# A change to a kernel

A Trainium2 kernel in Tile. Each change is traced through the code before it is run; then its result is given, and at the end why.

## The inputs

From the reference program:

~~~python
D_MODEL = 1024
BATCH = 1
SEQ = 1024
DEPTH = 1
DEC_BATCH = 8
DEC_SEQ = 1
PAST_LEN = 8192
PAGE_SIZE = 128
D_MIX = D_MODEL
GROUP_W = D_MIX // 4
S5_CH = 16
S5_GROUPS = GROUP_W // S5_CH
S5_P = 64
SSD_HEADDIM = 64
SSD_HEADS = GROUP_W // SSD_HEADDIM
SSD_NGROUPS = 2
SSD_N = 64
SSD_CONV = 4
SSD_XBC = GROUP_W + 2 * SSD_NGROUPS * SSD_N
SSD_CHUNK = 64
HG_EXPAND = 64
HG_HEADS = GROUP_W // HG_EXPAND
HG_DV = GROUP_W // HG_HEADS
LB_FLOOR = 1e-30
GLA_HEADS = 4
GLA_DK = GROUP_W // 2 // GLA_HEADS
GLA_DV = GROUP_W // GLA_HEADS
GLA_RANK = 16
GLA_TAU = 16.0
VEC_CHUNK = 32
D_FF = 4 * D_MODEL
EPS = 1e-6
SPLITS = (GROUP_W,
          GROUP_W, SSD_XBC, SSD_HEADS,
          HG_HEADS * HG_EXPAND, HG_HEADS * HG_EXPAND, HG_HEADS * HG_DV, GROUP_W,
          GLA_HEADS * GLA_DK, GLA_HEADS * GLA_DK, GLA_HEADS * GLA_DV, GROUP_W, GLA_RANK)
N_IN = sum(SPLITS)
SPLIT_POINTS = tuple(int(v) for v in np.cumsum(SPLITS)[:-1])
_first_inputs = setup_inputs
~~~

The reference program's inputs, by name, type and shape:

~~~text
x_prompt: float32 [1, 1024, 1024]
x_sample: float32 [8, 1, 1024]
state_s5_re: float32 [1, 8, 16, 64]
state_s5_im: float32 [1, 8, 16, 64]
state_ssd_conv: float32 [1, 8, 3, 512]
state_ssd: float32 [1, 8, 4, 64, 64]
state_hgrn: float32 [1, 8, 4, 64, 64]
state_gla: float32 [1, 8, 4, 32, 64]
norm_mix_g: float32 [1, 1024]
w_in: float32 [1, 1024, 2836]
s5_lam_re: float32 [1, 16, 64]
s5_lam_im: float32 [1, 16, 64]
s5_log_dt: float32 [1, 16]
s5_b_re: float32 [1, 16, 64, 16]
s5_b_im: float32 [1, 16, 64, 16]
s5_c_re: float32 [1, 16, 16, 64]
s5_c_im: float32 [1, 16, 16, 64]
s5_d: float32 [1, 256]
s5_w_glu: float32 [1, 256, 256]
s5_b_glu: float32 [1, 256]
ssd_conv_w: float32 [1, 4, 512]
ssd_conv_b: float32 [1, 512]
ssd_dt_bias: float32 [1, 4]
ssd_a_log: float32 [1, 4]
ssd_d: float32 [1, 4]
ssd_norm_g: float32 [1, 256]
hg_lb_logits: float32 [1, 256]
hg_norm_g: float32 [1, 256]
gla_w_gk2: float32 [1, 16, 128]
gla_b_gk: float32 [1, 128]
gla_norm_g: float32 [1, 64]
w_out: float32 [1, 1024, 1024]
norm_mlp_g: float32 [1, 1024]
w_up: float32 [1, 1024, 4096]
w_down: float32 [1, 4096, 1024]
norm_final_g: float32 [1024]
~~~

## The kernel

This version passes the check below. Parts that the changes do not touch are left out, as marked.

~~~python
import math
from contextlib import ExitStack
import numpy as np
import concourse.bass as bass
import concourse.tile as tile
from concourse import mybir
F32 = mybir.dt.float32
F32R = mybir.dt.float32r
I32 = mybir.dt.int32
AF = mybir.ActivationFunctionType
OP = mybir.AluOpType
T = 1032
TP = 1024
NS = 8
HW = [512, 520]
H0 = [0, 512]
CK = [[(0, 512)], [(0, 260), (260, 520)]]
WM = 520
EPS = 1e-6
MAGIC = 12582912.0
IN_TILES = {
    'u0': 'u', 'u1': 'u',
# ... lines 23 to 32 left out
IN_ORDER = ['u0', 'u1', 'hi0', 'hi1', 'hf0', 'hf1', 'hq0', 'hq1', 'gk0', 'gq0', 'gv0', 'gv1',
            'x0', 'x1', 'x2', 'x3', 'hg0', 'hg1', 'gg0', 'gg1', 'z0', 'z1']
S5_PERM = np.arange(256).reshape(8, 2, 16).transpose(1, 2, 0).reshape(256)
def _layout(items):
    d, o = {}, 0
    for n, w in items:
        d[n] = (o, w)
        o += w
    return d, o
PRM, NPRM = _layout([('g1', 8), ('g2', 8), ('gf', 8), ('cw', 16), ('cb', 4), ('dtb', 4), ('alog', 4),
# ... lines 43 to 45 left out
CST, NCST = _layout([('ident', 128), ('tri', 128), ('mneg', 128), ('o1024', 128), ('bo64', 128), ('o256', 128),
# ... lines 47 to 49 left out
    def put(n, v):
        o, w = CST[n]
        c[:, o:o + w] = v
# ... lines 53 to 71 left out
    def __init__(self, tc, off):
        self.tc, self.off = tc, off
    def __enter__(self):
        self.tc.cur_priority += self.off
    def __exit__(self, *a):
        self.tc.cur_priority -= self.off
def width(ap):
    return int(np.prod(ap.shape[1:]))
class Kern:
    def __init__(self, tc, ctx, I, O):
        self.tc, self.nc, self.ctx, self.I, self.O = tc, tc.nc, ctx, I, O
        self.uid = 0
        self.pe = self.lat = self.dlat = 0.0
    def first(self):
        return Prio(self.tc, -1000000)
    def n(self, s):
        self.uid += 1
        return f"{s}_{self.uid}"
    def b(self, shape, name='t'):
        pool, tag, nb = self.here[:3]
        return pool.tile([128] + list(shape), F32, tag='b' + tag, name=self.n(name), bufs=nb)
    def q8(self, shape, name='t'):
        pool, tag = self.here[:2]
        return pool.tile([128] + list(shape), F32, tag='q' + tag, name=self.n(name), bufs=2)
    def sm(self, shape, tag, dt=F32, bufs=1):
        return self.smp.tile([128] + list(shape), dt, tag=tag, name=self.n(tag), bufs=bufs)
    def px(self, name='px'):
        tags = self.here[3]
        tags.append(tags.pop(0))
        return self.ps.tile([128, 512], F32, tag=tags[0], name=self.n(name), bufs=2)
    def pm(self, name='pm'):
        return self.ps.tile([128, 512], F32, tag='pm', name=self.n(name), bufs=4)
    def prm(self, n):
        o, w = PRM[n]
        return self.PR[:, o:o + w]
    def p5(self, n):
        o, w = PS5[n]
        return self.P5[:, o:o + w]
    def cst(self, n):
        o, w = CST[n]
        return self.CS[:, o:o + w]
    def act(self, out, in_, f=AF.Copy, **k):
        self.lat += 250 + width(out) / 1.2
        return self.nc.scalar.activation(out, in_, f, **k)
    def dve(self, out):
        self.lat += 90 + width(out) / 0.96
    def tt(self, out, a, b_, op=OP.mult):
        self.dve(out)
        return self.nc.vector.tensor_tensor(out, a, b_, op)
    def ts(self, out, a, s1, s2=None, op0=OP.mult, op1=None):
        self.dve(out)
        if s2 is None:
            return self.nc.vector.tensor_scalar(out, a, s1, None, op0=op0)
        return self.nc.vector.tensor_scalar(out, a, s1, s2, op0=op0, op1=op1)
    def stt(self, out, a, s, b_, op0, op1):
        self.dve(out)
        return self.nc.vector.scalar_tensor_tensor(out, a, s, b_, op0=op0, op1=op1)
    def cp(self, out, a):
        self.dve(out)
        return self.nc.vector.tensor_copy(out, a)
    def after(self, inst, other):
        self.tc.add_manual_dep(inst.ins, other.ins.name, mybir.DependencyInfo(mybir.DependencyClass.NoSync, mybir.DependencyReason.DATA),
                               reason='order')
    def mm(self, out, l, r, start=True, stop=True, token=None):
        n, m = width(r), width(l)
        if l.dtype == F32R:
            self.pe += n / 2.4
        elif m > 64:
            self.pe += 426 if n < 128 else 1.7 * n
        else:
            self.pe += max(80, 1.05 * n) if m > 32 else max(34, 0.58 * n)
        i = self.nc.tensor.matmul(out, l, r, start=start, stop=stop)
        if token:
            self.tc.stamp_issue_order_token(i.ins, token)
        return i
    def dma(self, out, in_):
        self.dlat = 3200
        return self.nc.sync.dma_start(out, in_)
    def tr(self, out, in_, k=128, base=0):
        self.pe += 109
        o = CST['ident'][0]
        return self.nc.tensor.transpose(out, in_, self.CS[base:base + k, o + base:o + base + k])
    def split(self, hi, lo, x):
        self.act(hi, x)
        self.tt(lo, x, hi.bitcast(F32), OP.subtract)
    def mixed(self, hf, k, x):
        w = HW[hf]
        if 'dbg' in self.O:
            self.dma(self.O['dbg'][k, :, H0[hf]:H0[hf] + w], x[:, :w])
        if self.M[hf] is None:
            self.dma(self.MX[hf][k], x[:, :w])
            self.stored[hf].append(k)
        else:
            self.mix_split(hf, k, x)
    def mix_split(self, hf, k, x):
        M, w = self.M[hf], HW[hf]
        self.split(M[:, k, :w], M[:, 8 + k, :w], x[:, :w])
    def mix_load(self, hf, ks):
        w = HW[hf]
        for k in ks:
            x = self.mp.tile([128, WM], F32, tag='b', name=self.n('mx'), bufs=13)
            self.dma(x[:, :w], self.MX[hf][k])
            self.mix_split(hf, k, x)
    def wprep(self, src, off=-1000000, parts=1, pool=None, pin=False):
        with Prio(self.tc, off):
            pool, nb = (pool, 4) if pool else (self.wp, 2)
            raw = pool.tile([128, 1024], F32, tag='raw', name=self.n('raw'), bufs=2)
            hi = pool.tile([128, 1024], F32R, tag='hi', name=self.n('hi'), bufs=nb)
            lo = pool.tile([128, 1024], F32R, tag='lo', name=self.n('lo'), bufs=nb)
# ... lines 181 to 187 left out
    def mm3(self, hf, ps, whi, wlo, xhi, xlo, start, stop):
        for a, (w, x) in enumerate(((whi, xhi), (whi, xlo), (wlo, xhi))):
            for p, (c0, c1) in zip(ps, CK[hf]):
                self.mm(p[:, :c1 - c0], w, x[:, c0:c1], start=start and a == 0, stop=stop and a == 2)
    def rstd(self, out, ssq, newton=True):
        self.act(out, ssq, AF.Ln, bias=self.epsb)
        self.act(out, out, AF.Exp, scale=-0.5)
        if newton:
            n = out.shape[-1]
            t = self.sp.tile([128, 512], F32, tag='nw', name=self.n('nw'), bufs=1)[:, :n]
            self.tt(t, out, out)
            self.stt(t, ssq, EPS, t, OP.add, OP.mult)
            self.ts(t, t, -0.5, 1.5, OP.mult, OP.add)
            self.last = self.tt(out, out, t)
# ... lines 202 to 249 left out
    def wait(self):
        return self.lat * 1.5 + self.dlat + 400
    def need(self, hf, *names):
        return lambda: self.done[hf].issuperset(names)
    def setup(self):
        tc, nc, ctx = self.tc, self.nc, self.ctx
        pool = lambda n, **k: ctx.enter_context(tc.tile_pool(name=n, bufs=1, **k))
        self.cpool = pool("cp")
        self.wp = pool("wp")
# ... lines 259 to 262 left out
        self.PR = self.cpool.tile([128, NPRM], F32, name='PR')
        self.CS = self.cpool.tile([128, NCST], F32, name='CS')
        self.MK = self.cpool.tile([128, 80], I32, name='MK')
        with Prio(tc, -4000000):
            nc.sync.dma_start(self.PR, self.I['prm'])
            self.wdl = self.cpool.tile([128, 8, 32], F32, name='wdl')
            nc.sync.dma_start(self.wdl, self.I['w_dl'])
            self.tt(self.wdl, self.wdl, self.prm('g1')[:, :, None].to_broadcast([128, 8, 32]))
        self.epsb = self.cpool.tile([128, 1], F32, name='epsb')
        nc.vector.memset(self.epsb, EPS)
        self.PJ = [{n: self.dp.tile([64, 1024] if n in ('u0', 'u1') else [128, w], F32, name=f'pj{n}{h}') for n in IN_ORDER}
                   for h, w in enumerate(HW)]
        self.XD = [[self.dp.tile([128, w], F32, name=f'xd{h}{n}') for n in range(8)] for h, w in enumerate(HW)]
        self.MX = [[self.dp.tile([128, w], F32, name=f'mx{h}{n}') for n in range(8)] for h, w in enumerate(HW)]
        self.PJS = [self.dp.tile([128, NS], F32, name=f'pjs{s}') for s in range(2)]
        self.rpool = None
        self.steps = [None, None]
        self.stored, self.pdl, self.DL, self.dld = [[], []], [None, None], [None, None], [None, None]
        self.X, self.M, self.done = [None, None], [None, None], [set(), set()]
    def slab(self, name):
        return self.hp.tile([128, 16, WM], F32R, tag='H', name=self.n(name), bufs=1)
    def right(self, name):
        if self.rpool is not None:
            self.rpool.close()
        self.rpool = ExitStack()
        return self.rpool.enter_context(self.tc.tile_pool(name=name, bufs=1, reuse_waits='tile', side='right'))
    def slab_right(self, name):
        return self.right(name).tile([128, 16, WM], F32R, name=name)
    def rows(self, name):
        return self.hp.tile([128, WM], F32, tag='R', name=self.n(name), bufs=2)
    def prep_x(self, hf):
# ... lines 294 to 296 left out
        for k in range(8):
            if hf:
                x, sq = (self.sp.tile([128, WM], F32, tag='io', name=self.n(n), bufs=4)[:, :w] for n in ('x', 'sq'))
# ... lines 300 to 312 left out
            if k == 0:
                dl = self.ps.tile([128, 512], F32, tag='py', name=self.n('dl'), bufs=2)
# ... lines 315 to 319 left out
    def spill_dl(self, hf, R):
        w, dl = HW[hf], self.smp.tile([128, 136], F32, name=f'dl{hf}')
        for j in range(4):
            r, c1 = slice(32 * j, 32 * j + 32), w if j == 3 else 128 * j + 128
            self.tt(dl[r, :c1 - 128 * j], self.pdl[hf][r, :c1 - 128 * j], R[r, 128 * j:c1])
        nc = self.nc
        self.DL[hf], self.dld[hf] = dl, self.dp.tile([128, 136], F32, name=f'dld{hf}')
        nc.gpsimd.dma_start(self.dld[hf][:, :128], dl[:, :128])
        if hf:
            nc.gpsimd.dma_start(self.dld[hf][96:112, 128:136], dl[96:112, 128:136])
        self.done[hf].add('dl')
    def sum_rows(self, hf, ps, x, start, stop):
        for p, (c0, c1) in zip(ps, CK[hf]):
            self.mm(p[:, :c1 - c0], self.cst('o1024'), x[:, c0:c1], start, stop)
    def row_factors(self, hf, ps):
        R = self.rows('R')
        for p, (c0, c1) in zip(ps, CK[hf]):
            self.rstd(R[:, c0:c1], p[:, :c1 - c0])
        return R
    def square_factors(self, hf, ssq):
        ps = [self.px() for _ in CK[hf]]
        self.sum_rows(hf, ps, ssq, True, True)
        with self.first():
            return self.row_factors(hf, ps)
    def product(self, hf, wt, Hs, ks=range(8)):
        hi, lo = wt
        ps = [self.pm() for _ in CK[hf]]
        w = HW[hf]
        for k in ks:
            s = slice(k * 128, (k + 1) * 128)
            self.mm3(hf, ps, hi[:, s], lo[:, s], Hs[:, k, :w], Hs[:, 8 + k, :w], k == ks[0], k == ks[-1])
            yield
        return [(p[:, :c1 - c0], c0, c1) for p, (c0, c1) in zip(ps, CK[hf])]
    def inproj(self, hf):
        Hs, pend = self.X[hf], []
        ssq = self.sp.tile([128, WM], F32, tag='ssq', name=self.n('ssq'), bufs=1) if hf == 0 else None
        pr = [self.ps.tile([128, 512], F32, tag='py', name='pr', bufs=2)] if hf == 0 else None
        for i, name in enumerate(IN_ORDER):
# ... lines 358 to 370 left out
            wt = self.W0.pop(0) if self.W0 else self.wprep(self.I['w_in'][i])
            ps = yield from self.product(hf, wt, Hs)
            if i == 1 and hf == 0:
                self.sum_rows(hf, pr, self.sq0, True, True)
                with self.first():
                    self.R0 = self.row_factors(hf, pr)
                    self.R0_ins = self.last
                    self.spill_dl(0, self.R0)
                self.done[0].add('R0')
            pend.append((name, ps))
            if hf or i >= 2:
# ... lines 382 to 385 left out
    def spill(self, hf, R, name, ps):
        nc, w = self.nc, HW[hf]
        e = self.sp.tile([128, WM], F32, tag='io', name=self.n('ev'), bufs=4)
# ... lines 389 to 402 left out
        else:
# ... lines 404 to 407 left out
            nc.gpsimd.dma_start(self.PJ[hf][name], e[:, :w])
        self.done[hf].add(name)
    def get(self, hf, name):
        t = self.b([WM], name)
        self.dma(t[:, :HW[hf]], self.PJ[hf][name])
        return t
    def s5_setup(self):
        nc, P = self.nc, self.p5
        s5 = self.s5p
        self.P5 = s5.tile([128, NPS5], F32, name='P5')
        with Prio(self.tc, -1500000):
            for t, n in ((self.CS, 'cst'), (self.P5, 'ps5'), (self.MK, 'msk')):
                nc.sync.dma_start(t, self.I[n])
        w = 8
        g = lambda n: self.sm([w], 's5' + n)
        dt_, ar, th = g('a'), g('b'), g('c')
        self.aexp(dt_, P('ldt'), w)
# ... lines 425 to 445 left out
        self.L = L = s5.tile([128, 2, 8, 5], F32, name='Lpow')
# ... lines 447 to 482 left out
        def cmul(ore, oim, a_re, a_im, b_re, b_im, t1, t2, neg_im=False):
            self.tt(t1, a_re, b_re)
            self.tt(t2, a_im, b_im)
            self.tt(ore, t1, t2, OP.subtract)
            self.tt(t1, a_re, b_im)
            self.tt(t2, a_im, b_re)
            if neg_im:
                self.stt(oim, t1, -1.0, t2, OP.mult, OP.subtract)
            else:
                self.tt(oim, t1, t2, OP.add)
# ... lines 493 to 496 left out
        W = self.q8([2, 8, 128], 'W')
        self.Q = s5.tile([128, 2, 8, 128], F32, name='Q')
        wr, wi = self.b([8, 4, 16], 'wr'), self.b([8, 4, 16], 'wi')
        for dst, p0, step, br, bi, neg in ((W, 3, -1, bb[:, 0], bb[:, 1], False), (self.Q, 1, 1, v3('Cre'), v3('Cim'), True)):
# ... lines 501 to 505 left out
            for s in range(2):
                r = slice(64 * s, 64 * s + 64)
                for ri, x in ((0, wr), (1, wi)):
                    self.cp(dst[r, ri, :, 64 * s:64 * s + 64], x[r].rearrange("p g j c -> p g (j c)"))
        yield self.need(0, 'R0')
        p0, p1, p2 = g('s'), g('t'), g('u')
        self.ts(p0, th, 4.0 / (2 * math.pi))
# ... lines 513 to 532 left out
        self.sn, self.cs = s5.tile([128, 8, 128], F32, name='sn'), s5.tile([128, 8, 128], F32, name='cs')
# ... lines 534 to 538 left out
        self.m4 = s5.tile([128, 8], F32, name='m4')
        self.ts(a4, ar, 4.0)
        self.aexp(self.m4, a4, w)
        self.G = s5.tile([128, 2, 8, 128], F32, name='G')
# ... lines 543 to 559 left out
        Kd = self.dp.tile([2, 16, 8, 7, 16], F32, name='Kd')
# ... lines 561 to 568 left out
        self.TT = s5.tile([128, 8, 128], F32, name='TT')
# ... lines 570 to 576 left out
        self.hc = s5.tile([128, 2, 8], F32, name='hc')
        self.hl = s5.tile([128, 2, 8], F32, name='hl')
        nc.vector.memset(self.hl, 0.0)
        nc.vector.memset(self.hc, 0.0)
    def s5(self, hf):
        nc = self.nc
        ns = 8 * hf
        N = 128 + ns
        yd = self.dp.tile([128, 8, N], F32, name=f'yd{hf}')
        yield self.need(hf, 'u0', 'u1')
        U = self.q8([8, 128 + 2 * ns], 'U')
        if hf:
# ... lines 589 to 596 left out
        Y = self.q8([8, N], 'Y')
# ... lines 598 to 711 left out
    def vtok(self, v):
        V = self.b([4, 128], 'V')
        p = self.px()
        for c in range(4):
            self.tr(p[:, c * 128:(c + 1) * 128], v[:, c * 128:(c + 1) * 128])
        self.act(V, p.rearrange("p (a b) -> p a b", a=4))
        return V
    def srows(self, vs):
        p = self.px()
        for i in range(2):
            self.tr(p[:8, i * 128:(i + 1) * 128], vs[i][:, 512:520])
        s = self.sm([256], 'srow')
        self.act(s[:8], p[:8, :256])
        return s
    def gated(self, hf, nm, q, k, f, vn, Tp, H, sel, state, o_state, p_state, mixi, gn, gates):
        nc = self.nc
        KD = 128 // H
        w = HW[hf]
        vs = [self.get(hf, n) for n in vn]
        S = self.smp.tile([128, Tp, 5, 64], F32, tag=nm + 'S', name=self.n('S'))
# ... lines 732 to 736 left out
        Q = self.q8([Tp, H, 512], 'Q')
        nc.gpsimd.memset(Q, 0.0)
        yield
        V = [self.vtok(v) for v in vs]
        if hf:
            sv = self.dp.tile([8, 256], F32, name=nm + 'sv')
# ... lines 743 to 757 left out
        D = self.b([16, 32], 'D')
        self.tt(D, self.cst('id32')[:, None, :].to_broadcast([128, 16, 32]), dg[:, :16, None].to_broadcast([128, 16, 32]))
        P = self.q8([16, 128], 'P')
        nc.gpsimd.memset(P, 0.0)
        F = [None] * Tp
        yield [self.levels(t, Tp, H, KD, Q, k[t], f[t], D, P, F) for t in range(Tp)]
# ... lines 764 to 801 left out
        if hf:
            po = self.px('pos')
            sts, qbs = [], []
            for t in range(Tp):
# ... lines 806 to 810 left out
                qb = self.smp.tile([128, H, 8], F32, tag=nm + 'qb', name=self.n('qb'), bufs=Tp)
# ... lines 812 to 831 left out
        for ot in range(2):
            self.act(sq[:, ot, :w], o[ot][:, :w], AF.Square)
        yield self.need(hf, *gates)
        for ot in range(2):
            for c0, c1 in CK[hf]:
# ... lines 837 to 845 left out
    def levels(self, t, Tp, H, KD, Q, kt, ft, D, P, F):
# ... lines 847 to 849 left out
        at = slice(t * Hc, (t + 1) * Hc)
        for l in range(7):
# ... lines 852 to 888 left out
            nf = self.smp.tile([128, n2], F32, tag=f'F{l}', name=self.n('F'), bufs=2)
# ... lines 890 to 904 left out
    def hgrn_setup(self):
        lb, t = self.sm([2], 'lb'), self.sm([2], 'lbt')
        lg = self.prm('lbl')
        self.tt(t, lg, lg, OP.subtract)
        self.act(t, t, AF.Exp)
        self.nc.vector.reciprocal(lb, t)
        self.tt(t, t, lb)
        self.tt(lb, t, t, OP.subtract)
        self.lbf, self.ol = self.sm([2], 'lbf'), self.sm([2], 'lbo')
        self.ts(self.lbf, lb, 1e-30, None, OP.max)
        self.ts(self.ol, lb, -1.0, 1.0, OP.mult, OP.add)
    def hgrn(self, hf):
        yield self.need(hf, 'hf0', 'hf1', 'hq0', 'hq1', 'hi0', 'hi1')
        q, k, f = [], [], []
        w = HW[hf]
        for i in range(2):
            z = self.get(hf, f'hf{i}')
            sp, sn = self.b([WM], 'sp'), self.b([WM], 'sn')
            self.act(sp[:, :w], z[:, :w], AF.Sigmoid)
            self.act(sn[:, :w], z[:, :w], AF.Sigmoid, scale=-1.0)
            self.stt(sp[:, :w], sn[:, :w], self.lbf[:, i:i + 1], sp[:, :w], OP.mult, OP.add)
            self.ts(sn[:, :w], sn[:, :w], self.ol[:, i:i + 1])
            f.append(sp)
            k.append(sn)
        q = [self.get(hf, f'hq{i}') for i in range(2)]
        yield from self.gated(hf, 'hg', q, k, f, ['hi0', 'hi1'], 2, 2, self.cst('sel2'), self.I['st_hg'], self.O['s_hg'], self.O['p_hg'],
                   4, [self.prm('hng')[:, i:i + 1] for i in range(2)], ['hg0', 'hg1'])
    def gla(self, hf):
        w = HW[hf]
        yield self.need(hf, 'dl', 'gq0', 'gk0', 'gv0', 'gv1')
        dl, d = self.b([WM], 'dl'), self.dld[hf]
        self.dma(dl[:16, :512].rearrange("p (j n) -> p j n", j=4), bass.AP(tensor=d.tensor, offset=d.offset, ap=[[136, 16], [4352, 4], [1, 128]]))
        if hf:
            self.dma(dl[:16, 512:520], d[96:112, 128:136])
        yield
        al, t1 = self.b([WM], 'al'), self.b([WM], 'gt')
        bg = self.prm('bgk')
        for c0, c1 in CK[hf]:
            p = self.px()
            self.mm(p[:, :c1 - c0], self.prm('wgk')[:16], dl[:16, c0:c1])
            self.act(t1[:, c0:c1], p[:, :c1 - c0], AF.Abs, bias=bg)
            self.ts(al[:, c0:c1], p[:, :c1 - c0], bg, 0.0, OP.add, OP.min)
        self.act(t1[:, :w], t1[:, :w], AF.Exp, scale=-1.0)
        self.act(t1[:, :w], t1[:, :w], AF.Ln, bias=1.0)
        self.tt(al[:, :w], al[:, :w], t1[:, :w], OP.subtract)
        self.act(al[:, :w], al[:, :w], AF.Exp, scale=1.0 / 16)
        q = self.get(hf, 'gq0')
        self.ts(q[:, :w], q[:, :w], 32.0 ** -0.5)
        k = self.get(hf, 'gk0')
        yield from self.gated(hf, 'gl', [q], [k], [al], ['gv0', 'gv1'], 1, 4, self.cst('sel4'), self.I['st_gl'], self.O['s_gl'],
                   self.O['p_gl'], 6, [self.prm('gng')] * 2, ['gg0', 'gg1'])
    def ssd_setup(self):
        self.halo = self.smp.tile([128, 4, 3], F32, tag='halo', name='halo')
        self.nc.vector.memset(self.halo, 0.0)
        self.da = self.smp.tile([128, 4], F32, tag='da', name='da')
        self.aexp(self.da, self.prm('alog'), 4)
    def ssd_steps(self, hf):
        nc = self.nc
        yield self.need(hf, 'dl')
        dl = self.DL[hf]
        p = self.px()
        self.tr(p[:, :128], dl[:, :128])
        W = 20
        g = lambda n: self.sm([W], 'dt' + n)
        x = g('x')
        nc.vector.memset(x, 0.0)
        dtb = self.prm('dtb')
        self.tt(x[:, :16].rearrange("p (c h) -> p c h", h=4), p[:, :128].rearrange("p (c m) -> p c m", m=32)[:, :, 16:20],
                dtb[:, None, :].to_broadcast([128, 4, 4]), OP.add)
        if hf:
            self.tr(p[:8, 128:160], dl[96:128, 128:136], 32, 96)
            self.tt(x[:8, 16:], p[:8, 144:148], dtb[:8], OP.add)
        nx, e, d, s, s2, y, dt_ = (g(c) for c in 'nedsqyt')
        self.ts(nx, x, -1.0)
        self.tt(nx, nx, x, OP.min)
        self.aexp(e, nx, W)
        self.ts(d, e, 2.0, None, OP.add)
        nc.vector.reciprocal(d, d)
        self.tt(s, e, d)
        self.tt(s2, s, s)
        self.ts(y, s2, 2.0 / 15, 2.0 / 13, OP.mult, OP.add)
        for j in (11, 9, 7, 5, 3, 1):
            self.tt(y, y, s2)
            self.ts(y, y, 2.0 / j, None, OP.add)
        self.tt(y, y, s)
        self.stt(dt_, x, 0.0, y, OP.max, OP.add)
        la = g('l')
        v = lambda t: t.rearrange("p (c h) -> p c h", h=4)
        self.stt(v(la), v(dt_), -1.0, self.da[:, None, :].to_broadcast([128, 5, 4]), OP.mult, OP.mult)
        yield
        p = self.px()
        self.mm(p[:, 0:16], self.cst('tri'), la[:, :16])
        self.mm(p[:, 64:80], self.cst('ones'), la[:, :16])
        cum, tot, wt = g('c'), g('o'), g('w')
        self.cp(cum[:, :16], p[:, 0:16])
        self.cp(tot[:, :16], p[:, 64:80])
        self.tt(wt[:, :16], tot[:, :16], cum[:, :16], OP.subtract)
        self.act(wt[:, :16], wt[:, :16], AF.Exp)
        dec = self.sm([4, 2], 'dec')
        tv = tot[:, :16].rearrange("p (c g s) -> p c g s", g=2, s=2)
        for g_ in range(2):
            r = slice(64 * g_, 64 * g_ + 64)
            self.act(dec[r], tv[r, :, g_], AF.Exp)
        yield
        p = self.px()
        self.tr(p[:16, :128], cum[:, :16])
        cr = self.sm([128], 'cr')
        self.cp(cr[:16], p[:16, :128])
        cd = self.dp.tile([16, 128], F32, name=f'cd{hf}')
        self.dma(cd, cr[:16])
        self.steps[hf] = dt_, la, cum, wt, dec, cd
        self.done[hf].add('steps')
    def ssd(self, hf):
        nc = self.nc
        w = HW[hf]
        xa = []
        yield self.need(hf, 'x0', 'x1', 'x2', 'x3', 'steps')
        if hf:
            xs = self.sm([4, 8, 4], 'xs')
            self.dma(xs[:, :, :, 0:3], self.I['st_cv'])
        for i in range(4):
            x = self.b([3 + WM], 'xb')
            self.cp(x[:, 0:3], self.halo[:, i])
            self.dma(x[:, 3:3 + w], self.PJ[hf][f'x{i}'])
            self.cp(self.halo[:, i], x[:, 512:515])
            a = self.b([WM], 'xa')
            cw = lambda j: self.prm('cw')[:, 4 * i + j:4 * i + j + 1]
            cb = self.prm('cb')[:, i:i + 1]
            self.act(a[:, :512], x[:, :512], AF.Identity, scale=cw(0), bias=cb)
            for j in range(1, 4):
                self.stt(a[:, :512], x[:, j:j + 512], cw(j), a[:, :512], OP.mult, OP.add)
            if hf:
                self.cp(xs[:, i, :, 3], x[:, 515:523])
                self.act(a[:, 512:520], xs[:, i, :, 0], AF.Identity, scale=cw(0), bias=cb)
                for j in range(1, 4):
                    self.stt(a[:, 512:520], xs[:, i, :, j], cw(j), a[:, 512:520], OP.mult, OP.add)
            self.act(a[:, :w], a[:, :w], AF.Silu)
            xa.append(a)
        if hf:
            self.dma(self.O['p_cv'], self.halo)
            self.dma(self.O['s_cv'], xs[:, :, :, 1:4])
        X, B, C = xa[:2], xa[2], xa[3]
        dt_, la, cum, wt, dec, cd = self.steps[hf]
        E = self.q8([16, 128], 'E')
        self.dma(E, bass.AP(tensor=cd.tensor, offset=cd.offset, ap=[[0, 128], [1, 2048]]))
        V, Vw = self.q8([2, 4, 256], 'V'), None
        V, Vw = V[:, 0], V[:, 1]
        for c0 in (0, 2):
            p = self.px()
            for c in (c0, c0 + 1):
                for i in range(2):
                    self.tr(p[:, (c - c0) * 256 + i * 128:(c - c0) * 256 + i * 128 + 128], X[i][:, c * 128:(c + 1) * 128])
            self.tt(V[:, c0:c0 + 2].rearrange("p c (h v) -> p (c h) v", v=64), p.rearrange("p (a v) -> p a v", v=64),
                    dt_[:, c0 * 4:c0 * 4 + 8, None].to_broadcast([128, 8, 64]))
        self.tt(Vw.rearrange("p c (h v) -> p (c h) v", v=64), V.rearrange("p c (h v) -> p (c h) v", v=64),
                wt[:, :16, None].to_broadcast([128, 16, 64]))
        Bt = self.vtok(B)
        S = self.smp.tile([128, 5, 2, 64], F32, tag='ssS', name=self.n('S'))
        ca = self.carry['ss']
        if hf:
            self.cp(S[:, 0], ca)
        else:
            nc.vector.memset(S[:, 0], 0.0)
        yield
        p = self.px('kv')
        for c in range(4):
            for g_ in range(2):
                self.mm(p[64 * g_:64 * g_ + 64, c * 128:(c + 1) * 128], Bt[:, c, 64 * g_:64 * g_ + 64],
                        Vw[:, c, g_ * 128:(g_ + 1) * 128])
        for c in range(4):
            for s_ in range(2):
                self.stt(S[:, c + 1, s_], S[:, c, s_], dec[:, c, s_:s_ + 1], p[:, c * 128 + s_ * 64:c * 128 + s_ * 64 + 64],
                         OP.mult, OP.add)
        if hf:
            self.dma(self.O['p_ssd'], S[:, 4])
        else:
            self.cp(ca, S[:, 4])
        ec = [self.b([4, 128], 'ec') for _ in range(2)]
        Ev = E.rearrange("p (c g s) i -> p c g s i", g=2, s=2)
        for g_ in range(2):
            for s_ in range(2):
                r = slice(64 * s_, 64 * s_ + 64)
                self.act(ec[g_][r], Ev[r, :, g_, s_], AF.Exp)
        for j in range(16):
            self.stt(E[:, j], E[:, j], cum[:, j:j + 1], self.cst('mneg'), OP.subtract, OP.min)
        self.act(E, E, AF.Exp)
        yield
        Eg = E.rearrange("p (c g s) i -> p c g s i", g=2, s=2)
        for g_ in range(2):
            r = slice(64 * g_, 64 * g_ + 64)
            p = self.px()
            for c in range(4):
                self.mm(p[:, c * 128:(c + 1) * 128], B[r, c * 128:(c + 1) * 128], C[r, c * 128:(c + 1) * 128])
            pv = p.rearrange("p (c i) -> p c i", c=4)
            for s_ in range(2):
                self.tt(Eg[:, :, g_, s_], Eg[:, :, g_, s_], pv)
        yield
        y = [self.b([WM], 'y') for _ in range(2)]
        for g_ in range(2):
            pa, pi = self.px('pa'), self.px('pi')
            for c in range(4):
                for s_ in range(2):
                    h = 2 * g_ + s_
                    self.mm(pa[64 * s_:64 * s_ + 64, c * 128:(c + 1) * 128], V[:, c, h * 64:h * 64 + 64], E[:, c * 4 + h])
            r = slice(64 * g_, 64 * g_ + 64)
            for c in range(4):
                self.mm(pi[:, c * 128:(c + 1) * 128], S[r, c].rearrange("p s v -> p (s v)"), C[r, c * 128:(c + 1) * 128])
            yv = y[g_][:, :512]
            self.tt(yv, pi, ec[g_].rearrange("p a b -> p (a b)"))
            self.tt(yv, yv, pa, OP.add)
        if hf:
            ds = self.sm([4], 'ds')
            self.act(ds[:8], la[:8, 16:], AF.Exp)
            sr = self.srows(X)
            srv = sr[:8].rearrange("p (h v) -> p h v", v=64)
            self.tt(srv, srv, dt_[:8, 16:, None].to_broadcast([8, 4, 64]))
            sd = self.dp.tile([8, 256], F32, name='ssdv')
            dd = self.dp.tile([8, 4], F32, name='ssdd')
            self.dma(sd, sr[:8])
            self.dma(dd, ds[:8])
            db = self.sm([8, 2], 'sdb')
            for g_ in range(2):
                self.dma(db[64 * g_:64 * g_ + 64], bass.AP(tensor=dd.tensor, offset=dd.offset + g_ * 2, ap=[[0, 64], [4, 8], [1, 2]]))
            pos = self.px('pos')
            cb = self.sm([2, 8], 'scb')
            nc.vector.memset(cb, 0.0)
            for g_ in range(2):
                r = slice(64 * g_, 64 * g_ + 64)
                self.cp(cb[r, g_], C[r, 512:520])
            for s_ in range(2):
                st, vb = self.b([8, 64], 'sst'), self.b([8, 64], 'svb')
                self.dma(st, self.I['st_ssd'][:, s_])
                for g_ in range(2):
                    self.dma(vb[64 * g_:64 * g_ + 64], bass.AP(tensor=sd.tensor, offset=sd.offset + (2 * g_ + s_) * 64,
                                                               ap=[[0, 64], [256, 8], [1, 64]]))
                self.tt(st, st, db[:, :, s_:s_ + 1].to_broadcast([128, 8, 64]))
                self.tt(vb, vb, B[:, 512:520, None].to_broadcast([128, 8, 64]))
                self.tt(st, st, vb, OP.add)
                self.dma(self.O['s_ssd'][:, s_], st)
                yield
                out = pos[64 * s_:64 * s_ + 64, :16].rearrange("p (g b) -> p g b", b=8)
                for b_ in range(8):
                    self.mm(out[:, :, b_], st[:, b_], cb[:, :, b_])
            for g_ in range(2):
                self.act(y[g_][:, 512:520], pos[:, g_ * 8:g_ * 8 + 8])
        sq = []
        yield self.need(hf, 'z0', 'z1')
        for g_ in range(2):
            z = self.get(hf, f'z{g_}')
            self.stt(y[g_][:, :w], X[g_][:, :w], self.prm('dsk')[:, g_:g_ + 1], y[g_][:, :w], OP.mult, OP.add)
            self.tt(y[g_][:, :w], y[g_][:, :w], z[:, :w])
            q = self.b([WM], 'ysq')
            self.act(q[:, :w], y[g_][:, :w], AF.Square)
            sq.append(q)
        yield
        rs = self.b([WM], 'yrs')
        for c0, c1 in CK[hf]:
            p = self.px()
            for g_ in range(2):
                self.mm(p[:, :c1 - c0], self.cst('o256'), sq[g_][:, c0:c1], g_ == 0, g_ == 1)
            self.rstd(rs[:, c0:c1], p[:, :c1 - c0], newton=False)
        for g_ in range(2):
            self.stt(y[g_][:, :w], y[g_][:, :w], self.prm('sng')[:, g_:g_ + 1], rs[:, :w], OP.mult, OP.mult)
            self.mixed(hf, 2 + g_, y[g_])
    def sumsq(self, hf, x, n, ssq):
        w = HW[hf]
        if n == 0:
            self.act(ssq[:, :w], x, AF.Square)
        else:
            sq = self.sp.tile([128, WM], F32, tag='io', name=self.n('sq'), bufs=4)
            self.act(sq[:, :w], x, AF.Square)
            self.tt(ssq[:, :w], ssq[:, :w], sq[:, :w], OP.add)
    def outproj(self, hf):
        nc, w = self.nc, HW[hf]
        H2 = self.slab('h2')
        ssq = self.sp.tile([128, WM], F32, tag='ssq', name=self.n('ssq'), bufs=1)
        for n in range(8):
            wt = self.wprep(self.I['w_out'][n])
            x = self.sp.tile([128, WM], F32, tag='io', name=self.n('x2'), bufs=4)[:, :w]
            nc.sync.dma_start(x, self.I['xT'][n, :, H0[hf]:H0[hf] + w])
            ps = yield from self.product(hf, wt, self.M[hf], (0, 1, 4, 5, 6, 7, 2, 3))
            with self.first():
                for p, c0, c1 in ps:
                    self.tt(x[:, c0:c1], p, x[:, c0:c1], OP.add)
                g = self.prm('g2')[:, n:n + 1]
                self.act(H2[:, n, :w], x, AF.Copy, scale=g)
                self.stt(H2[:, 8 + n, :w], x, g, H2[:, n, :w].bitcast(F32), OP.mult, OP.subtract)
                self.sumsq(hf, x, n, ssq)
                nc.gpsimd.dma_start(self.XD[hf][n], x)
        return H2, ssq
    def mlp(self, hf, H2, ssq):
        nc, w = self.nc, HW[hf]
        X2 = self.fp.tile([128, 8, WM], F32, tag='X2', name=self.n('X2'), bufs=1)
        for n in range(8):
            nc.sync.dma_start(X2[:, n, :w], self.XD[hf][n])
        R = None
        for fb in range(8):
            A = []
            for f in range(4):
                wt = self.wprep(self.I['w_up'][fb * 4 + f])
                a = self.fp.tile([128, 2, WM], F32R, tag='a', name=self.n('a'), bufs=4)
                ps = yield from self.product(hf, wt, H2)
                if R is None:
                    R = self.square_factors(hf, ssq)
                with self.first():
                    for p, c0, c1 in ps:
                        r = self.sp.tile([128, WM], F32, tag='io', name=self.n('r'), bufs=4)[:, :c1 - c0]
                        self.stt(r, p, 0.0, R[:, c0:c1], OP.max, OP.mult)
                        self.act(a[:, 0, c0:c1], r, AF.Square)
                        self.tt(r, r, r)
                        self.tt(a[:, 1, c0:c1], r, a[:, 0, c0:c1].bitcast(F32), OP.subtract)
                A.append(a)
            if hf and fb == 7:
                break
            for q in range(4):
                hi, lo = self.wprep(self.I['w_dn'][fb, q])
                pp = [[self.pm() if n2 == 0 or not hf else self.px() for _ in CK[hf]] for n2 in range(2)]
                for n2, f0, f1 in ((0, 0, 3), (1, 0, 3), (0, 3, 4), (1, 3, 4)) if q == 0 else ((0, 0, 4), (1, 0, 4)):
                    for f in range(f0, f1):
                        s = slice(n2 * 512 + f * 128, n2 * 512 + f * 128 + 128)
                        self.mm3(hf, pp[n2], hi[:, s], lo[:, s], A[f][:, 0, :w], A[f][:, 1, :w], f == 0, f == 3)
                        yield
                    if f1 == 4:
                        n = q * 2 + n2
                        with self.first():
                            for p, (c0, c1) in zip(pp[n2], CK[hf]):
                                self.tt(X2[:, n, c0:c1], p[:, :c1 - c0], X2[:, n, c0:c1], OP.add)
        ssq = self.sp.tile([128, WM], F32, tag='ssq', name=self.n('ssq'), bufs=1)
        if hf:
            yield from self.close(A, X2, ssq)
            return
        for n in range(8):
            self.sumsq(hf, X2[:, n, :w], n, ssq)
        R = self.square_factors(hf, ssq)
        for n in range(8):
            x = X2[:, n, :w]
            self.stt(x, x, self.prm('gf')[:, n:n + 1], R[:, :w], OP.mult, OP.mult)
            nc.sync.dma_start(self.O['y'][n, :, H0[hf]:H0[hf] + w], x)
    def close(self, A, X2, ssq):
        nc = self.nc
        W = [self.wprep(self.I['w_dn'][7, q], pool=self.late, pin=True) for q in range(4)]
        for c0, c1 in CK[1]:
            for n in range(8):
                hi, lo = W[n // 2]
                p = self.pm()[:, :c1 - c0]
                for f in range(4):
                    s = slice(n % 2 * 512 + f * 128, n % 2 * 512 + f * 128 + 128)
                    for a, (wt, i) in enumerate(((hi, 0), (hi, 1), (lo, 0))):
                        self.mm(p, wt[:, s], A[f][:, i, c0:c1], f == 0 and a == 0, f == 3 and a == 2)
                yield
                x = X2[:, n, c0:c1]
                sq = ssq[:, c0:c1] if n == 0 else self.sp.tile([128, WM], F32, tag='io', name=self.n('sq'), bufs=4)[:, c0:c1]
                with self.first():
                    self.tt(x, p, x, OP.add)
                    self.act(sq, x, AF.Square)
                    if 0 < n < 7:
                        self.tt(ssq[:, c0:c1], ssq[:, c0:c1], sq, OP.add)
                    self.act(x, x, AF.Copy, scale=self.prm('gf')[:, n:n + 1])
            p = self.px()[:, :c1 - c0]
            self.mm(p, self.cst('o1024'), ssq[:, c0:c1], True, False)
            self.mm(p, self.cst('o1024'), sq, False, True)
            with self.first():
                R = self.rows('R')[:, c0:c1]
                self.rstd(R, p)
                for n in range(0, 8, 2):
                    x = X2[:, n:n + 2, c0:c1]
                    self.tt(x, x, R[:, None].to_broadcast([128, 2, c1 - c0]))
                    nc.sync.dma_start(self.O['y'][n:n + 2, :, H0[1] + c0:H0[1] + c1].rearrange("n p c -> p n c"), x)
    def main(self):
        yield from self.inproj(0)
        self.yp = self.right('yp')
        self.done[0].add('yp')
        yield from self.inproj(1)
        yield self.need(0, 'mix')
        a = yield from self.outproj(0)
        self.fp = self.right('fp')
        yield from self.mlp(0, *a)
        yield self.need(1, 'mix')
        self.tc.keep_in_program_order(self.nc.scalar.preload_act_table_set('natural_log_exp_and_others'))
        a = yield from self.outproj(1)
        self.mid.close()
        self.late = self.ctx.enter_context(self.tc.tile_pool(name="late", bufs=1, reuse_waits='tile'))
        yield from self.mlp(1, *a)
    def side(self):
        yield from self.s5_setup()
        self.hgrn_setup()
        self.ssd_setup()
        yield from self.s5(0)
        yield from self.hgrn(0)
        yield from self.ssd(0)
        self.done[0].add('ssd')
        yield from self.s5(1)
        self.s5p_close()
        mb = self.mid.enter_context(self.tc.tile_pool(name="mb", bufs=1, reuse_waits='tile'))
        self.M[1] = mb.tile([128, 16, WM], F32R, name='mixB')
        self.mix_load(1, self.stored[1])
        self.here[3][:] = ['px', 'py']
        yield [self.hgrn(1), self.ssd_steps(1)]
        yield from self.gla(1)
        yield from self.ssd(1)
        self.done[1].add('mix')
    def side2(self):
        yield self.need(0, 'yp')
        self.here[0] = self.yp
        yield from self.ssd_steps(0)
        yield from self.gla(0)
        self.M[0] = self.slab_right('mixA')
        self.mix_load(0, self.stored[0])
        yield self.need(0, 'ssd')
        self.done[0].add('mix')
    def run(self):
        tc = self.tc
        self.setup()
        es = self.ctx
        self.smp = es.enter_context(tc.tile_pool(name="smp", bufs=1))
        self.carry = {n: self.smp.tile([128, t, 64], F32, tag='ca' + n, name='ca' + n) for n, t in (('hg', 2), ('gl', 1), ('ss', 2))}
        self.mid = mid = ExitStack()
        self.mp = mid.enter_context(tc.tile_pool(name="mp", bufs=1))
        e5 = ExitStack()
        self.s5p = e5.enter_context(tc.tile_pool(name="s5p", bufs=1))
        self.s5p_close = e5.close
        here = [self.mp, '', 13, ['px']]
        self.here, self.W0 = here, []
        with Prio(self.tc, -2000000):
            for k, sq in enumerate(self.prep_x(0)):
                if k == 0:
                    self.sq0 = sq
                else:
                    with Prio(self.tc, 500000):
                        self.tt(self.sq0, self.sq0, sq, OP.add)
        self.px1 = self.prep_x(1)
        self.drive(self.main(), (self.side(), here), (self.side2(), [None, 'y', 7, ['py']]))
        self.rpool.close()
OUTS = {
    'y': (8, 128, T), 'p_s5': (128, 2, 8), 's_s5': (128, 2, 8, 8), 'p_cv': (128, 4, 3), 's_cv': (128, 4, 8, 3),
    'p_ssd': (128, 2, 64), 's_ssd': (128, 2, 8, 64), 'p_hg': (128, 2, 64), 's_hg': (128, 2, 8, 64),
    'p_gl': (128, 1, 64), 's_gl': (128, 1, 8, 64),
}
def lay_in(d):
    f = np.float32
    A = lambda n: np.asarray(d[n])
    c = np.ascontiguousarray
    out = {}
    x = np.concatenate([A('x_prompt')[0], A('x_sample')[:, 0]], 0)
    out['xT'] = c(x.T.reshape(8, 128, T))
    w = A('w_in')[0]
    tiles = []
    for n in IN_ORDER:
        rs = IN_TILES[n]
        if rs == 'u':
            i = int(n[1])
            t = w[:, S5_PERM[i * 128:(i + 1) * 128]]
        else:
            t = np.concatenate([w[:, r[0]:r[1]] if isinstance(r, tuple) else np.zeros((1024, r), f) for r in rs], 1)
        tiles.append(t.reshape(8, 128, 128).transpose(1, 0, 2).reshape(128, 1024))
    out['w_in'] = c(np.stack(tiles))
    t = np.concatenate([w[:, 2820:2836], w[:, 1024:1028], np.zeros((1024, 12), f)], 1)
    out['w_dl'] = c(t.reshape(8, 128, 32).transpose(1, 0, 2))
    wo = A('w_out')[0]
    wo = np.concatenate([wo[S5_PERM], wo[256:]], 0)
    out['w_out'] = c(wo.reshape(8, 128, 8, 128).transpose(2, 1, 0, 3).reshape(8, 128, 1024))
    out['w_up'] = c(A('w_up')[0].reshape(8, 128, 32, 128).transpose(2, 1, 0, 3).reshape(32, 128, 1024))
    out['w_dn'] = c(A('w_down')[0].reshape(8, 4, 128, 4, 2, 128).transpose(0, 3, 2, 4, 1, 5).reshape(8, 4, 128, 1024))
    out['cst'], out['msk'] = host_consts()
    ch = lambda v, k: v.reshape(k, 128).T
    pr = np.zeros((128, NPRM), f)
    def put(n, v):
        o, wd = PRM[n]
        pr[:, o:o + wd] = v
    put('g1', ch(A('norm_mix_g')[0], 8))
    put('g2', ch(A('norm_mlp_g')[0], 8))
    put('gf', ch(A('norm_final_g'), 8))
    put('cw', A('ssd_conv_w')[0].reshape(4, 4, 128).transpose(2, 1, 0).reshape(128, 16))
    put('cb', ch(A('ssd_conv_b')[0], 4))
    put('dtb', np.broadcast_to(A('ssd_dt_bias')[0], (128, 4)))
    put('alog', np.broadcast_to(A('ssd_a_log')[0], (128, 4)))
    put('dsk', ch(np.repeat(A('ssd_d')[0], 64), 2))
    put('sng', ch(A('ssd_norm_g')[0], 2))
    put('lbl', ch(A('hg_lb_logits')[0], 2))
    put('hng', ch(A('hg_norm_g')[0], 2))
    put('bgk', ch(A('gla_b_gk')[0], 1))
    put('gng', np.tile(A('gla_norm_g')[0], 2)[:, None])
    pr[:16, PRM['wgk'][0]:PRM['wgk'][0] + 128] = A('gla_w_gk2')[0]
    out['prm'] = pr
    p5 = np.zeros((128, NPS5), f)
    def put5(n, v):
        o, wd = PS5[n]
        p5[:, o:o + wd] = v
    gp = lambda v: v.reshape((8, 2, 64) + v.shape[2:]).transpose((1, 2, 0) + tuple(range(3, v.ndim + 1))).reshape(128, -1)
    put5('lre', gp(A('s5_lam_re')[0]))
    put5('lim', gp(A('s5_lam_im')[0]))
    put5('ldt', gp(np.broadcast_to(A('s5_log_dt')[0][:, None], (16, 64))))
    put5('bglu', ch(A('s5_b_glu')[0][S5_PERM], 2))
    put5('Bre', gp(A('s5_b_re')[0]))
    put5('Bim', gp(A('s5_b_im')[0]))
    put5('Cre', gp(A('s5_c_re')[0].transpose(0, 2, 1)))
    put5('Cim', gp(A('s5_c_im')[0].transpose(0, 2, 1)))
    put5('sd', np.repeat(A('s5_d')[0].reshape(8, 2, 16).transpose(1, 0, 2).reshape(2, 128), 64, 0))
    i = np.arange(128)
    put5('dsel', i[:, None] % 64 - 48 == np.arange(16)[None, :])
    put5('iota', np.broadcast_to(i[None, :], (128, 128)))
    wg = A('s5_w_glu')[0][S5_PERM][:, S5_PERM]
    put5('wglu', wg.reshape(2, 128, 256).transpose(1, 0, 2).reshape(128, 512))
    out['ps5'] = p5
    s5 = lambda v: v[0].reshape(8, 8, 2, 64).transpose(2, 3, 1, 0).reshape(128, 8, 8)
    out['st_s5'] = c(np.stack([s5(A('state_s5_re')), s5(A('state_s5_im'))]))
    out['st_cv'] = c(A('state_ssd_conv')[0].reshape(8, 3, 4, 128).transpose(3, 2, 0, 1))
    out['st_ssd'] = c(A('state_ssd')[0].reshape(8, 2, 2, 64, 64).transpose(1, 3, 2, 0, 4).reshape(128, 2, 8, 64))
    out['st_hg'] = c(A('state_hgrn')[0].reshape(8, 2, 2, 64, 64).transpose(2, 3, 1, 0, 4).reshape(128, 2, 8, 64))
    out['st_gl'] = c(A('state_gla')[0].reshape(8, 128, 64).transpose(1, 0, 2).reshape(128, 1, 8, 64))
    return out
def lay_out(r):
    c = np.ascontiguousarray
    y = np.asarray(r['y']).reshape(1024, T).T
    s5 = lambda v: v.reshape(2, 64, 8).transpose(2, 0, 1).reshape(1, 1, 16, 64)
    s5s = lambda v: v.reshape(2, 64, 8, 8).transpose(3, 2, 0, 1).reshape(1, 8, 16, 64)
    p, s = np.asarray(r['p_s5']), np.asarray(r['s_s5'])
    outs = (
        y[:TP].reshape(1, TP, 1024), y[TP:].reshape(NS, 1, 1024),
        s5(p[:, 0]), s5(p[:, 1]),
        np.asarray(r['p_cv']).transpose(2, 1, 0).reshape(1, 1, 3, 512),
        np.asarray(r['p_ssd']).reshape(2, 64, 2, 64).transpose(0, 2, 1, 3).reshape(1, 1, 4, 64, 64),
        np.asarray(r['p_hg']).reshape(2, 64, 2, 64).transpose(2, 0, 1, 3).reshape(1, 1, 4, 64, 64),
        np.asarray(r['p_gl']).reshape(1, 1, 4, 32, 64),
        s5s(s[:, 0]), s5s(s[:, 1]),
        np.asarray(r['s_cv']).transpose(2, 3, 1, 0).reshape(1, 8, 3, 512),
        np.asarray(r['s_ssd']).reshape(2, 64, 2, 8, 64).transpose(3, 0, 2, 1, 4).reshape(1, 8, 4, 64, 64),
        np.asarray(r['s_hg']).reshape(2, 64, 2, 8, 64).transpose(3, 2, 0, 1, 4).reshape(1, 8, 4, 64, 64),
        np.asarray(r['s_gl']).reshape(4, 32, 8, 64).transpose(2, 0, 1, 3).reshape(1, 8, 4, 32, 64),
    )
    return tuple(c(o) for o in outs)
def build(tc, I, O):
    with ExitStack() as ctx:
        Kern(tc, ctx, I, O).run()
def kernel(**inputs):
    import concourse.bacc as _bacc
    from concourse.bass_utils import run_bass_kernel_spmd as _run
    nc = _bacc.Bacc("TRN2", target_bir_lowering=False, num_devices=1)
    arrays = {f"in_{k}_dram": v for k, v in lay_in(inputs).items()}
    I = {k[3:-5]: nc.dram_tensor(k, v.shape, mybir.dt.from_np(v.dtype), kind="ExternalInput").ap() for k, v in arrays.items()}
    O = {k: nc.dram_tensor(f"out_{k}_dram", s, F32, kind="ExternalOutput").ap() for k, s in OUTS.items()}
    with tile.TileContext(nc, schedule_with_timeline_sim=True) as tc:
        build(tc, I, O)
    r = _run(nc, [arrays], core_ids=[0])
    return lay_out({k: r.results[0][f"out_{k}_dram"] for k in OUTS})
~~~

## The check

Each version is built for the chip and then run in the instruction-level simulator with its race detector on. The run must end, and the outputs must be finite and agree with the reference within bounds. A version can fail by a data race, a semaphore race, a deadlock, NaN or inf, wrong values, a read of memory that it has not written, or a refusal by the build. The simulator fills memory that was never written with NaN and refuses most reads of bytes that still belong to an earlier tile. Tile gives a tile its slot at its first write; tiles of one tag take their slots in the order in which the code first writes them, while other ready work may be reordered; a deadlock over slots is found when the kernel is built.

## Change 1, to the kernel above

~~~diff
--- before.py
+++ after.py
@@ -1149,6 +1149,7 @@
                 self.act(y[g_][:, 512:520], pos[:, g_ * 8:g_ * 8 + 8])
         sq = []
         yield self.need(hf, 'z0', 'z1')
+        self.done[hf].add('ssdy')
         for g_ in range(2):
             z = self.get(hf, f'z{g_}')
             self.stt(y[g_][:, :w], X[g_][:, :w], self.prm('dsk')[:, g_:g_ + 1], y[g_][:, :w], OP.mult, OP.add)
@@ -1166,6 +1167,7 @@
         for g_ in range(2):
             self.stt(y[g_][:, :w], y[g_][:, :w], self.prm('sng')[:, g_:g_ + 1], rs[:, :w], OP.mult, OP.mult)
             self.mixed(hf, 2 + g_, y[g_])
+        self.done[hf].add('ssd')
     def sumsq(self, hf, x, n, ssq):
         w = HW[hf]
         if n == 0:
@@ -1291,9 +1293,7 @@
         self.ssd_setup()
         yield from self.s5(0)
         yield from self.hgrn(0)
-        yield from self.ssd(0)
-        self.done[0].add('ssd')
-        yield from self.s5(1)
+        yield [self.ssd(0), self.s5_late()]
         self.s5p_close()
         mb = self.mid.enter_context(self.tc.tile_pool(name="mb", bufs=1, reuse_waits='tile'))
         self.M[1] = mb.tile([128, 16, WM], F32R, name='mixB')
@@ -1303,6 +1303,9 @@
         yield from self.gla(1)
         yield from self.ssd(1)
         self.done[1].add('mix')
+    def s5_late(self):
+        yield self.need(0, 'ssdy')
+        yield from self.s5(1)
     def side2(self):
         yield self.need(0, 'yp')
         self.here[0] = self.yp
~~~

### Trace

1. Hunks in order.
   - `ssd` gains `self.done[hf].add('ssdy')` after `yield self.need(hf, 'z0', 'z1')`; this is Python bookkeeping only.
   - `ssd` gains `self.done[hf].add('ssd')` after its last `mixed`.
   - `side` replaces the serial `ssd(0)`, add, `s5(1)` with `yield [self.ssd(0), self.s5_late()]`. This touches pool `mp` tags `b` (13) and `q` (2), PSUM tag `px` (2) and small `smp` tags.
   - The new generator `s5_late` waits on `need(0, 'ssdy')` and then runs `s5(1)`.

2. Can a `need` never be met? `'ssdy'` for half 0 is added once `ssd(0)` resumes with z0 and z1 spilled by `inproj(0)`, which does not depend on `side`. `ssd(0)` also needs `'steps'`, which `side2` adds in `ssd_steps(0)`, as before. `s5(1)` needs half 1's `u0`, `u1` from `inproj(1)`. `main` goes there after `inproj(0)` and adds `'yp'` itself. No ring of flags forms. `drive` is left out, but a list of generators whose children yield a `need` already occurs in `[self.hgrn(1), self.ssd_steps(1)]`: both start with one.

3. Who reads `'ssd'`? `side2` has `yield self.need(0, 'ssd')`, then adds `'mix'`. The flag now follows `self.mixed(hf, 2 + g_, y[g_])` for g_=0,1, so mix rows 2 and 3 are issued before it. Adding `'ssd'` to `done[1]` has no printed reader.

4. Does row 2 or 3 get lost between spill and slab? `mixed(0, ...)` either stores to `MX[0][k]` and appends to `stored[0]` while `M[0]` is None, or splits straight into `M[0]`. `side2` sets `M[0]` and calls `mix_load(0, self.stored[0])` with no yield between, so no k falls between. For half 1, `s5(1)` ends before the list does, and only then comes `self.M[1] = mb.tile(...)` and `mix_load(1, ...)`. Both orders are covered.

5. How long do the two really overlap? After `'ssdy'` is added, `ssd(0)` does not yield until both z passes are issued: g_=0 allocates z, ysq; g_=1 allocates z, ysq. Then comes a bare `yield`, then a last segment with `rs`, one `px` for half 0 (`CK[0]` has one chunk), `rstd`, two `stt` and two `mixed`. So exactly one `ssd` segment can fall among `s5(1)` segments.

6. Tag `q`, two slots. `ssd(0)` holds E and V. Their last uses are `self.mm(pa..., V[...], E[...])`, issued before `'ssdy'`. `s5(1)` allocates `U` and `Y` only later, so no `q` tile of `ssd` still has unissued readers. The wait on a slot points only backwards.

7. Tag `b`, 13 slots. At the bare yield the tiles of `ssd(0)` with uses still to come are y[0], y[1], ysq0 and ysq1: four. X[0] and X[1] had their last read in the `dsk` stt, and xb, Bt, ec and both z are finished. `rs` is first written only after the last reads of ysq0 and ysq1, so it makes no fifth. `mixed` takes no `b` tile, since `split` writes directly into M. `s5(1)` may therefore hold at most 9 live across its own segments (13 − 4). `s5`'s printed `mp` tiles are U and Y, both `q`; lines 598 to 711 are left out, so its `b` count stays unread.

8. Tag `px`, two slots. The last `ssd` segment allocates one `px` and reads it in `rstd` before ending; it holds none over the bare yield. A cycle over `px` slots alone would need `s5(1)` to hold both slots over one of its yields, with their last reads issued later. Those lines are left out too. This is the second open point.

9. Small tiles of one buffer: does the tail of `ssd(0)` still read `cum`, `dec`, `wt`, `dt` or `srow`, which `s5(1)` could displace? The tail reads only `prm('dsk')`, `prm('sng')`, `cst('o256')`, X, y, z, sq and rs. `rstd(..., newton=False)` skips tag `nw`. Nothing is exposed.

10. S5 state: could the overlap change `hc`, `hl` or the tables in `s5p`? `ssd` touches none. `self.s5p_close()` runs after the list, when both children are exhausted, so no `s5` instruction is issued after the pool ends. DRAM names carry `hf` (`yd1`), separate from `cd0`.

11. Data ordering: all accesses are on pool tiles, DRAM tiles included, or on the kernel's DRAM input and output tensors, so Tile derives the semaphores from tracked accesses; interleaving the generation adds no untracked access.

12. Weighing: flags, mix rows, `q` slots, small tags and pool closing hold. The riskiest new access is the first write of `rs` and its `px` among the live tiles of `s5(1)`. It is bounded by the single bare `yield` and by the `px` being consumed in its own segment. A slot deadlock is the only fault that remains possible; the forecast is a pass.

Verdict before the run: it passes the check (chance of passing: 77 in 100).

### Result

The version passed the check.

## Why change 1 passed

A near version deadlocked:

~~~text
DeadlockException: Deadlock detected!
Tile U_505_3328 (needed by I-3329, InstMemset from kernel.py::589) is waiting for a slot of tag 'q' of pool 'mp' (bufs=2); all of that tag's slots are held by E_498_3303, V_499_3305.
Tile hi_675_4395 (needed by I-4398, InstActivation from kernel.py::115) is waiting for a slot of tag 'hi' of pool 'wp' (bufs=2); all of that tag's slots are held by hi_662_4304, hi_667_4342.
Tile raw_714_4556 (needed by I-4559, InstDMACopy from kernel.py::183) is waiting for a slot of tag 'raw' of pool 'wp' (bufs=2); all of that tag's slots are held by raw_674_4394, raw_680_4434.
[cut]
~~~

From that version to this one:

~~~diff
--- before.py
+++ after.py
@@ -1150,4 +1150,5 @@
         sq = []
         yield self.need(hf, 'z0', 'z1')
+        self.done[hf].add('ssdy')
         for g_ in range(2):
             z = self.get(hf, f'z{g_}')
@@ -1293,5 +1294,5 @@
         yield from self.s5(0)
         yield from self.hgrn(0)
-        yield [self.ssd(0), self.s5(1)]
+        yield [self.ssd(0), self.s5_late()]
         self.s5p_close()
         mb = self.mid.enter_context(self.tc.tile_pool(name="mb", bufs=1, reuse_waits='tile'))
@@ -1303,4 +1304,7 @@
         yield from self.ssd(1)
         self.done[1].add('mix')
+    def s5_late(self):
+        yield self.need(0, 'ssdy')
+        yield from self.s5(1)
     def side2(self):
         yield self.need(0, 'yp')
~~~

The weak place is tag `q` of pool `mp`, which has two slots. `ssd(0)` fills both with `E` and `V`, and `s5(1)` asks for `U` and then `Y` from the same tag.

The near version ran `yield [self.ssd(0), self.s5(1)]`. Its message shows `U_505_3328`, needed by the memset I-3329, waiting while `E_498_3303` and `V_499_3305` hold both slots. The first write of `U` had been issued inside the span in which `ssd(0)` still had uses of `E` and `V` to come. Those uses were likely held behind `s5(1)` tiles of a shared tag such as `px`, which depend on `U`. The printed message does not name that link. The `hi` and `raw` waits are likely knock-on effects.

In this version `s5_late` begins with `yield self.need(0, 'ssdy')`, and `'ssdy'` is added only after `yield self.need(hf, 'z0', 'z1')`. The last reads, `self.mm(pa[...], V[...], E[...])`, precede that point. `U` therefore waits only on instructions issued earlier. The rest of `ssd(0)` takes no `q` tile.

The rule comes from the stated slot order of Tile and from the message: a tile must not need a slot whose holder's last use is issued later and depends on it.

On a chip. No chip run of this version is shown, and a pass in the simulator leaves that open.

The trace in hindsight. The forecast was right. Step 6 decided it: the last reads of `E` and `V` come before `'ssdy'`, and `U` comes after.

Step 9 is false where it says the tail "reads only" its list. `rstd` also reads `self.epsb`, as bias, and the PSUM tile `p`. `epsb` stays in `cpool`, so nothing breaks.

The counts in steps 5, 7 and 8 hold: one remaining `ssd` segment, four live `b` tiles, at most nine left for `s5(1)`, and one `px`.

Steps 7 and 8 rested on the left-out body of `s5`, and step 2 on the left-out `drive`. The pass settles that `b` and `px` do not deadlock in this build.

To carry over. When two generators that share a pool are interleaved, find for each small tag the last use of its held tiles, and check that the other generator's first write to that tag is issued only after it, unless a slot is left for that write or the last use does not depend on it.
